# A change to a kernel

A Trainium2 kernel in Tile. Each change is traced through the code before it is run; then its result is given, and at the end why.

## The inputs

From the reference program:

~~~python
D_MODEL = 2048
BATCH = 1
SEQ = 256
DEPTH = 4
N_MIXERS = 3
PLE_DIM = 256
EPS = 1e-6
NEG = -1e30
BIG = 1e4
SB_HEADS = 16
SB_HEAD_DIM = D_MODEL // SB_HEADS
SB_WIDTH = SB_HEADS * SB_HEAD_DIM
SB_QBLOCK = 128
NSA_HEADS = 16
NSA_KV_GROUPS = 4
NSA_HEAD_DIM = D_MODEL // NSA_HEADS
NSA_WIDTH = NSA_HEADS * NSA_HEAD_DIM
NSA_CMP_LEN = 32
NSA_CMP_STRIDE = 16
NSA_SEL_LEN = 64
NSA_SEL_TOPK = 16
NSA_WINDOW = 512
NSA_QBLOCK = 64
NSA_N_BRANCH = 3
NSA_IN_DIM = (NSA_HEADS * NSA_HEAD_DIM + 6 * NSA_KV_GROUPS * NSA_HEAD_DIM
              + NSA_N_BRANCH * NSA_HEADS + NSA_WIDTH)
GM_GROUPS = 16
GM_CHUNK = 128
GM_WIDTH = D_MODEL
GM_GROUP_DIM = GM_WIDTH // GM_GROUPS
N_A = (DEPTH + 2) // 3
N_B = (DEPTH + 1) // 3
N_C = DEPTH // 3
kernel_name = "hybrid_sb_nsa_gmlp_decoder"
_drawn_inputs = setup_inputs
def setup_inputs(seed: int = 0) -> dict:
    key = jax.random.key(seed)
    ks = jax.random.split(key, 24)
    f32 = jnp.float32
    def normal(k, shape, scale):
        return jax.random.normal(k, shape, f32) * scale
    Dh = NSA_HEAD_DIM
    return {
        "x": normal(ks[0], (BATCH, SEQ, D_MODEL), 1.0),
        "p": normal(ks[1], (DEPTH, BATCH, SEQ, PLE_DIM), 1.0),
        "norm_g": 1.0 + normal(ks[2], (DEPTH, D_MODEL), 0.02),
        "final_norm_g": 1.0 + normal(ks[3], (D_MODEL,), 0.02),
        "ple_proj": normal(ks[4], (DEPTH, PLE_DIM, D_MODEL), PLE_DIM ** -0.5),
        "ple_gate": normal(ks[5], (DEPTH, D_MODEL, D_MODEL), D_MODEL ** -0.5),
        "sb_w_in": normal(ks[6], (N_A, D_MODEL, 4 * SB_WIDTH), D_MODEL ** -0.5),
        "sb_w_out": normal(ks[7], (N_A, SB_WIDTH, D_MODEL), SB_WIDTH ** -0.5),
        "nsa_w_in": normal(ks[8], (N_B, D_MODEL, NSA_IN_DIM), D_MODEL ** -0.5),
        "nsa_cmp_pos_k": normal(ks[9], (N_B, NSA_CMP_LEN, Dh), 0.1),
        "nsa_cmp_pos_v": normal(ks[10], (N_B, NSA_CMP_LEN, Dh), 0.1),
        "nsa_cmp_k_w1": normal(ks[11], (N_B, NSA_CMP_LEN * Dh, Dh), (NSA_CMP_LEN * Dh) ** -0.5),
        "nsa_cmp_k_w2": normal(ks[12], (N_B, Dh, Dh), Dh ** -0.5),
        "nsa_cmp_v_w1": normal(ks[13], (N_B, NSA_CMP_LEN * Dh, Dh), (NSA_CMP_LEN * Dh) ** -0.5),
        "nsa_cmp_v_w2": normal(ks[14], (N_B, Dh, Dh), Dh ** -0.5),
        "nsa_w_out": normal(ks[15], (N_B, NSA_WIDTH, D_MODEL), NSA_WIDTH ** -0.5),
        "gm_w_in": normal(ks[16], (N_C, D_MODEL, 3 * GM_WIDTH), D_MODEL ** -0.5),
        "gm_v_norm_g": 1.0 + normal(ks[17], (N_C, GM_WIDTH), 0.02),
        "gm_w_s": normal(ks[18], (N_C, GM_GROUPS, GM_CHUNK, GM_CHUNK), GM_CHUNK ** -0.5),
        "gm_b_s": 1.0 + normal(ks[19], (N_C, GM_GROUPS, GM_CHUNK), 0.1),
        "gm_w_out": normal(ks[20], (N_C, GM_WIDTH, D_MODEL), GM_WIDTH ** -0.5),
    }
def setup_inputs(seed=0):
    import zlib
    import numpy as np
    out = dict(_drawn_inputs(seed))
    spreads = {}
    factors = {'norm_g': 3.312,
     'final_norm_g': 2.936,
     'nsa_cmp_pos_k': 8.0,
     'nsa_cmp_pos_v': 3.666,
     'gm_v_norm_g': 8.0}
    for name, (base, spread) in spreads.items():
        noise = np.random.default_rng([zlib.crc32(name.encode()), seed]).standard_normal(out[name].shape)
        drawn = base * np.exp(spread * noise) if base else spread * noise
        out[name] = __import__('jax').numpy.asarray(drawn.astype(out[name].dtype))
    for name, factor in factors.items():
        out[name] = (out[name] * factor).astype(out[name].dtype)
    return out
~~~

## The kernel

This version passes the check below.

~~~python
from contextlib import ExitStack
import numpy as np
import concourse.bass as bass
import concourse.tile as tile
from concourse import mybir
from concourse._compat import with_exitstack
F32 = mybir.dt.float32
F32R = mybir.dt.float32r
AF = mybir.ActivationFunctionType
ALU = mybir.AluOpType
AX = mybir.AxisListType
P = 128
D = 2048
S = 256
KT = D // P
DEPTH = 4
EPS = 1e-6
HD = 128
H = 16
G = 4
NCMP = 15
CMP_LEN = 32
CMP_STRIDE = 16
SCALE = HD ** -0.5
BIG = 1e30
SLOPES = [float(s) for s in np.exp2(-8.0 * np.arange(1, H + 1) / H).astype(np.float32)]
LNEXP = "natural_log_exp_and_others"
EXP = "exp_and_others"
FINAL_G, VNORM_G = DEPTH, DEPTH + 1
RAW_BUFS = 3
SPLIT_AHEAD = 3
LEAD = 4
class Trunk:
    def __init__(self, ctx, tc, a, out):
        self.tc, self.nc, self.a, self.out = tc, tc.nc, a, out
        ec = ctx.enter_context
        self.const = ec(tc.tile_pool(name="const", bufs=1))
        self.wp = ec(tc.tile_pool(name="wp", bufs=1))
        self.tmp = ec(tc.tile_pool(name="tmp", bufs=2))
        self.acc = ec(tc.tile_pool(name="acc", bufs=3, space=bass.MemoryType.PSUM))
        self.pp = ec(tc.tile_pool(name="pp", bufs=1, space=bass.MemoryType.PSUM))
        ec(tc.manual_schedule())
        self.steps, self.units, self.bg, self.urgent = [], [], [], []
        self.before_load, self.before_cut, self.after_cut = {}, {}, {}
        c = self.const
        self.x = c.tile([P, KT, S], F32, name="x")
        self.act = [c.tile([P, KT, 2, S], F32R, name=f"act{i}") for i in range(2)]
        self.ssq = c.tile([P, S], F32, name="ssq")
        self.pools = []
        self.psplit = c.tile([P, 2, 2, S], F32R, name="psplit")
    def bank(self, tag):
        return self.pp.tile([P, 512], F32, tag=tag, name=f"ps_{tag}")
    def split(self, hi, lo, src, scale=None):
        nc = self.nc
        if scale is None:
            nc.scalar.activation(hi, src, AF.Copy)
            nc.vector.tensor_sub(lo, src, hi.bitcast(F32))
        else:
            nc.scalar.activation(hi, src, AF.Copy, scale=scale)
            nc.vector.scalar_tensor_tensor(lo, src, scale, hi.bitcast(F32), op0=ALU.mult,
                                           op1=ALU.subtract)
    def stacked(self, out, src, row):
        self.nc.scalar.activation(out, src, AF.Copy)
        r = slice(row, row + 32)
        self.nc.vector.tensor_sub(out[r], src[r], out[r].bitcast(F32))
    def mm3(self, out, l, r, start=False, stop=False):
        mm = self.nc.tensor.matmul
        mm(out, l[0], r[0], start=start, stop=False, skip_group_check=True)
        mm(out, l[0], r[1], start=False, stop=False, skip_group_check=True)
        mm(out, l[1], r[0], start=False, stop=stop, skip_group_check=True)
    def g_of(self, row, k):
        return self.gv[:, row * KT + k:row * KT + k + 1]
    def hook(self, f):
        self.steps.append((None, f))
    def unit(self, ap, cols, pe, split=True):
        self.steps.append((len(self.units), pe))
        self.units.append((ap, cols, split))
    def load(self):
        raw = self.wp.tile([P, 2, 1024], F32, name="raw", bufs=RAW_BUFS)
        i = self.loaded
        (a, n, _), (b, m, _) = (self.units + [(None, 0, None)])[i:i + 2]
        step = b.offset - a.offset if m and a.tensor.name == b.tensor.name else 0
        if n == m and step > 0 and i not in self.before_load:
            self.nc.sync.dma_start(raw[:, :, :n], bass.AP(tensor=a.tensor, offset=a.offset,
                                                          ap=[[n, P], [step, 2], [1, n]]))
        else:
            for j, (ap, c) in enumerate(((a, n), (b, m))):
                if i + j in self.before_load:
                    self.before_load[i + j]()
                for n, t in enumerate(self.pieces(i + j, c)):
                    if n:
                        self.load_tile(n)
                    self.nc.sync.dma_start(raw[:, j, t], ap[:, t])
        for j in range(2):
            self.raw[i + j] = raw[:, j]
        self.loaded += 2
    def pieces(self, i, cols):
        n = cols // 2 if i == 0 else cols
        return [slice(c, c + n) for c in range(0, cols, n)] if cols else []
    def cut(self):
        _, cols, split = self.units[self.n_cut]
        if self.n_cut in self.before_cut:
            self.before_cut[self.n_cut]()
        raw = self.raw.pop(self.n_cut)
        if split:
            wh = self.wp.tile([P, 1024], F32R, name="wh", bufs=SPLIT_AHEAD + 1)
            wl = self.wp.tile([P, 1024], F32R, name="wl", bufs=SPLIT_AHEAD + 1)
            for n, t in enumerate(self.pieces(self.n_cut, cols)):
                if n:
                    self.cut_tile(n)
                self.split(wh[:, t], wl[:, t], raw[:, t])
            self.ops[self.n_cut] = (wh, wl)
        else:
            self.ops[self.n_cut] = (raw, None)
        if self.n_cut in self.after_cut:
            self.after_cut[self.n_cut]()
        self.n_cut += 1
    def run(self):
        self.raw, self.ops, self.loaded, self.n_cut = {}, {}, 0, 0
        n = len(self.units)
        for i, f in self.steps:
            if i is None:
                f()
                continue
            while self.urgent:
                g = self.urgent.pop(0)
                if next(g, True) is None:
                    self.bg.append(g)
            while self.n_cut <= min(i + SPLIT_AHEAD, n - 1):
                while self.loaded <= min(self.n_cut // 2 * 2 + 2 * RAW_BUFS - 2, n - 1):
                    self.load()
                self.cut()
            self.resume()
            f(*self.ops.pop(i))
    def resume(self):
        self.bg += self.urgent
        self.urgent = []
        for g in list(self.bg):
            try:
                next(g)
            except StopIteration:
                self.bg.remove(g)
    def drain(self):
        while self.bg or self.urgent:
            self.resume()
    def fm(self, w, n, act, post):
        for u in self.fm_units(w, n, act, post):
            self.unit(*u)
    def fm_lead(self, tiles, between=None):
        us = [self.fm_units(*t, bank="A" if i == LEAD - 1 else None)
              for i, t in enumerate(tiles[:LEAD])]
        for h in range(2):
            if h == 1 and between:
                between()
            for u in us:
                self.unit(*u[h])
        for t in tiles[LEAD:]:
            self.fm(*t)
    def fm_units(self, w, n, act, post, joined=False, bank=None):
        st = {}
        def half(hf):
            def pe(wh, wl):
                mm = self.nc.tensor.matmul
                if hf == 0:
                    st["ps"] = (self.bank(bank).rearrange("p (a s) -> p a s", a=2) if bank else
                                self.acc.tile([P, 2, S], F32, name="acc"))
                ps = st["ps"]
                for j in range(8):
                    k = hf * 8 + j
                    if joined:
                        c = slice(j * P, (j + 1) * P)
                        self.mm3(ps[:, 0], (wh[:, c], wl[:, c]), (act[:, k, 0], act[:, k, 1]),
                                 start=k == 0, stop=k == KT - 1)
                        continue
                    mm(ps, wh[:, j * P:(j + 1) * P], act[:, k], start=k == 0, stop=False,
                       skip_group_check=True)
                    mm(ps[:, 0], wl[:, j * P:(j + 1) * P], act[:, k, 0], start=False,
                       stop=k == KT - 1, skip_group_check=True)
                if hf == 1:
                    self.bg.append(post(ps))
            return pe
        return [(w[n, hf], 1024, half(hf)) for hf in range(2)]
    def tm_units(self, w, nb, act, post, banks=None):
        st = {}
        def part(q):
            def pe(wh, wl):
                mm = self.nc.tensor.matmul
                if q == 0:
                    st["ps"] = [self.bank(b) for b in banks] if banks else [
                        self.acc.tile([P, 512], F32, name="acc") for _ in range(2)]
                for i in range(2):
                    ps = st["ps"][i]
                    t = slice(i * P, (i + 1) * P)
                    for j in range(2):
                        k = 2 * q + j
                        w_h, w_l = wh[:, j * 512:(j + 1) * 512], wl[:, j * 512:(j + 1) * 512]
                        mm(ps, act[:, k, 0, t], w_h, start=k == 0, stop=False)
                        mm(ps, act[:, k, 0, t], w_l, start=False, stop=False)
                        mm(ps, act[:, k, 1, t], w_h, start=False, stop=k == KT - 1)
                if q == 7:
                    self.urgent.append(post(st["ps"]))
            return pe
        return [(w[nb, q], 1024, part(q)) for q in range(8)]
    def tm(self, w, nb, act, post):
        for u in self.tm_units(w, nb, act, post):
            self.unit(*u)
    def joined(self, ps, out):
        t = self.tmp.tile([P, S], F32, name="t_lo")
        self.nc.scalar.activation(t, ps[:, 1], AF.Copy)
        self.nc.vector.tensor_add(out, ps[:, 0], t)
    def scaled(self, ps, by, out=None):
        j = self.tmp.tile([P, S], F32, name="t_join")
        self.joined(ps, j)
        out = j if out is None else out
        self.nc.vector.tensor_mul(out, j, by)
        return out
    def constants(self):
        nc, c, a = self.nc, self.const, self.a
        nc.scalar.preload_act_table_set(LNEXP)
        self.gv = c.tile([P, 6 * KT], F32, name="gv")
        nc.scalar.dma_start(self.gv, a["gvec"])
        self.ones = c.tile([P, P], F32, name="ones")
        self.ident = c.tile([P, P], F32, name="ident")
        self.tri = c.tile([P, P], F32R, name="tri")
        self.nones = c.tile([P, P], F32R, name="nones")
        t = self.tmp.tile([P, P], F32, name="tri32", bufs=1)
        nc.vector.memset(self.ones, 1.0)
        nc.vector.memset(t, -1.0)
        nc.vector.tensor_copy(self.nones, t)
        nc.gpsimd.affine_select(t, t, pattern=[[-1, P]], base=0, channel_multiplier=1,
                                compare_op=ALU.is_ge, fill=0.0)
        nc.vector.tensor_copy(self.tri, t)
        nc.gpsimd.affine_select(self.ident, self.ones, pattern=[[-1, P]], base=0,
                                channel_multiplier=1, compare_op=ALU.is_equal, fill=0.0)
    def load_tile(self, k, n=1):
        self.nc.sync.dma_start(self.x[:, k:k + n], self.a["xT"][:, k:k + n])
    def cut_tile(self, k):
        self.split(self.act[0][:, k, 0], self.act[0][:, k, 1], self.x[:, k], self.g_of(0, k))
    def load_x(self):
        nc = self.nc
        def load(q):
            return lambda: self.load_tile(2 * q, 2 if q else 1)
        def cut(q):
            def f():
                for k in range(2 * q, 2 * q + 2 if q else 1):
                    self.cut_tile(k)
            return f
        sums = self.tmp.tile([P, 4, S], F32, name="proj")[:, :2]
        def squares(q):
            def f():
                t = sums
                if q:
                    t = self.bank("AB"[q % 2]).rearrange("p (a b) -> p a b", a=2)
                nc.scalar.activation(t, self.x[:, 2 * q:2 * q + 2], AF.Square)
                if q:
                    nc.vector.tensor_add(sums, sums, t)
                if q == KT // 2 - 1:
                    nc.vector.tensor_add(self.ssq, sums[:, 0], sums[:, 1])
            return f
        for q in range(KT // 2):
            self.before_load[2 * q] = load(q)
            self.before_cut[2 * q] = cut(q)
            self.after_cut[2 * q + 1] = squares(q)
    def square(self, k):
        nc = self.nc
        if k == 0:
            nc.gpsimd.tensor_mul(self.ssq, self.x[:, k], self.x[:, k])
        else:
            sq = self.tmp.tile([P, S], F32, name="sq")
            nc.gpsimd.tensor_mul(sq, self.x[:, k], self.x[:, k])
            nc.gpsimd.tensor_add(self.ssq, self.ssq, sq)
    def rsqrt(self, out, ms, t):
        nc = self.nc
        nc.scalar.activation(t, ms, AF.Ln)
        nc.scalar.activation(out, t, AF.Exp, scale=-0.5)
        nc.vector.tensor_scalar(ms, ms, -0.5, None, op0=ALU.mult)
        nc.vector.tensor_mul(ms, ms, out)
        nc.vector.tensor_mul(ms, ms, out)
        nc.vector.scalar_tensor_tensor(out, ms, 1.5, out, op0=ALU.add, op1=ALU.mult)
    def rstd(self):
        nc = self.nc
        ps = self.bank("E")
        mm = nc.tensor.matmul
        mm(ps[:, :S], self.ones, self.ssq, start=True, stop=True)
        for i in range(2):
            mm(ps[:, S + i:S + i + 1], self.ssq[:, i * P:(i + 1) * P], self.ones[:, :1],
               start=False, stop=True, skip_group_check=True)
        w = S + 2
        ms, t, self.r = (self.tmp.tile([P, S + 2], F32, name=n, bufs=1)
                         for n in ("ms", "ms_t", "rstd"))
        nc.scalar.preload_act_table_set(LNEXP)
        nc.vector.tensor_scalar(ms, ps[:, :w], 1.0 / D, EPS, op0=ALU.mult, op1=ALU.add)
        self.rsqrt(self.r, ms, t)
        self.rb = self.r[:, :S]
        self.rq = self.tmp.tile([P, S], F32, name="rstd_q", bufs=1)
        nc.vector.tensor_scalar(self.rq, self.r[:, :S], SCALE, None, op0=ALU.mult)
    def rt(self, i):
        return self.r[:, S + i:S + i + 1]
    def begin_layer(self, layer, name):
        def f():
            self.close_pools()
            self.mid = self.open_pool(name)
            self.bg.append(gen())
        def gen():
            for _ in range(KT - 2 if layer == 0 else 3):
                yield
            self.rstd()
            p = self.tmp.tile([P, 4, S], F32, name="proj")[:, :2]
            self.nc.sync.dma_start(p, self.a["pT"][layer])
            for _ in range(2 * RAW_BUFS):
                yield
            self.split(self.psplit[:, :, 0], self.psplit[:, :, 1], p)
        self.hook(f)
    def open_pool(self, name):
        stack = ExitStack()
        self.pools.append(stack)
        return stack.enter_context(self.tc.tile_pool(name=name, bufs=1))
    def close_pools(self, keep=0):
        self.drain()
        while len(self.pools) > keep:
            self.pools.pop().close()
    def out_proj(self, w, act_in, act_out, between=None):
        nc = self.nc
        def post_of(n):
            def gen(ps):
                xk = self.x[:, n]
                nc.vector.tensor_add(xk, ps[:, 0], xk)
                nc.vector.tensor_add(xk, ps[:, 1], xk)
                yield
                self.split(act_out[:, n, 0], act_out[:, n, 1], xk)
            return gen
        self.fm_lead([(w, n, act_in, post_of(n)) for n in range(KT)], between)
    def ple(self, layer, act_in, act_out):
        nc, a = self.nc, self.a
        st = {}
        def proj(q):
            def pe(wh, wl):
                ps = [self.bank("A"), self.bank("B")]
                p = self.psplit
                for j in range(4):
                    o = ps[j // 2][:, (j % 2) * S:(j % 2 + 1) * S]
                    for k in range(2):
                        c = slice(k * 512 + j * P, k * 512 + (j + 1) * P)
                        self.mm3(o, (wh[:, c], wl[:, c]), (p[:, k, 0], p[:, k, 1]), start=k == 0,
                                 stop=k == 1)
                def gen():
                    t = self.tmp.tile([P, 4, S], F32, name="proj")
                    for j in range(2):
                        nc.scalar.activation(t[:, 2 * j:2 * j + 2],
                                             ps[j].rearrange("p (a b) -> p a b", a=2), AF.Copy)
                    st["proj"] = t
                    return
                    yield
                self.bg.append(gen())
            return pe
        def post_of(n):
            def gen(ps):
                xk = self.x[:, n]
                sg = self.tmp.tile([P, S], F32, name="sg")
                pr = st["proj"][:, n % 4]
                last = layer + 1 == DEPTH and n + 1 == KT
                if last:
                    self.last = ps, pr
                    return
                self.joined(ps, sg)
                yield
                nc.scalar.activation(sg, sg, AF.Sigmoid)
                nc.vector.tensor_mul(sg, sg, pr)
                nc.vector.tensor_add(xk, xk, sg)
                self.square(n)
                yield
                if layer + 1 < DEPTH:
                    self.split(act_out[:, n, 0], act_out[:, n, 1], xk, self.g_of(layer + 1, n))
                else:
                    nc.scalar.activation(xk, xk, AF.Copy, scale=self.g_of(FINAL_G, n))
            return gen
        def proj_unit(q):
            self.unit(a["ple_proj"][layer, q], 1024, proj(q))
        tiles = [(a["ple_gate"][layer], n, act_in, post_of(n)) for n in range(KT)]
        self.fm_lead(tiles[:3], between=lambda: proj_unit(0))
        self.fm(*tiles[3])
        for q in range(1, 4):
            proj_unit(q)
            for n in range(4 * q, 4 * q + 4):
                last = layer + 1 == DEPTH and n + 1 == KT
                for u in self.fm_units(*tiles[n], joined=last):
                    self.unit(*u)
    def last_norm(self):
        nc = self.nc
        x, m = self.x, self.mid
        xk = x[:, KT - 1]
        ps, pr = self.last
        sg, sq, msh, t, r, eps = (m.tile([P, w], F32, name=n) for n, w in (
            ("gate", S), ("sq", S), ("msh", S), ("ln", S), ("r", S), ("eps", 1)))
        nc.vector.memset(eps, EPS)
        sums, rp = self.bank("E")[:, :S], self.bank("D")
        mm = nc.tensor.matmul
        mm(sums, self.ones, self.ssq, start=True, stop=True)
        nc.scalar.activation(sg, ps[:, 0], AF.Sigmoid)
        nc.scalar.preload_act_table_set(LNEXP)
        nc.vector.tensor_mul(sg, sg, pr)
        nc.vector.tensor_add(xk, xk, sg)
        nc.vector.tensor_mul(sq, xk, xk)
        mm(sums, self.ones, sq, start=False, stop=True, skip_group_check=True)
        nc.scalar.activation(t, sums, AF.Ln, scale=1.0 / D, bias=eps)
        nc.scalar.activation(r, t, AF.Exp, scale=-0.5)
        nc.vector.tensor_scalar(msh, sums, -0.5 / D, -0.5 * EPS, op0=ALU.mult, op1=ALU.add)
        nc.scalar.activation(xk, xk, AF.Copy, scale=self.g_of(FINAL_G, KT - 1))
        nc.vector.tensor_mul(msh, msh, r)
        nc.vector.tensor_mul(msh, msh, r)
        nc.vector.scalar_tensor_tensor(rp[:, :S], msh, 1.5, r, op0=ALU.add, op1=ALU.mult)
        nc.gpsimd.tensor_scalar(t, msh, 1.5, None, op0=ALU.add)
        nc.gpsimd.tensor_mul(t, t, r)
        o = [m.tile([P, n, S], F32, name=f"o{i}") for i, n in enumerate((1, 2, 3, 2, 3, 2, 3))]
        k = 0
        for i, y in enumerate(o):
            n = y.shape[1]
            e, q, by = ((nc.vector, nc.sync, rp[:, :S]), (nc.gpsimd, nc.scalar, t))[i in (1, 5)]
            e.tensor_mul(y, x[:, k:k + n], by[:, None].to_broadcast([P, n, S]))
            q.dma_start(self.out[:, k:k + n], y)
            k += n
    def sb(self, layer, j, act_in, act_out):
        nc, a = self.nc, self.a
        w = a["sb_qkz"][j]
        st = {}
        W = S + P
        v_bufs = 2 if layer == 0 else 1
        def v_post(hg):
            def gen(ps):
                v = self.mid.tile([P, 2, 512], F32R, name="v", bufs=v_bufs)
                v1 = self.mid.tile([P, 512], F32, name="v1", bufs=v_bufs)
                self.split(v[:, 0], v[:, 1], ps[0], self.rt(0))
                nc.scalar.activation(v1, ps[1], AF.Copy, scale=self.rt(1))
                st["v", hg] = v, v1
                return
                yield
            return gen
        def qk_post(h, which):
            def gen(ps):
                n = S if which == "q" else P
                t = self.mid.tile([P, S], F32, name=which + "32", bufs=2)
                self.scaled(ps, self.rq if which == "q" else self.rb, t)
                yield
                o = self.mid.tile([P, 2, n], F32R, name=which, bufs=2)
                self.split(o[:, 0], o[:, 1], t[:, :n])
                st[which, h] = o, t
                if which == "k":
                    yield
                    yield
                    yield from attend(h)
            return gen
        def clear(t):
            d = t.rearrange("p (a b) -> p a b", b=P)[:, 0:3:2]
            nc.gpsimd.affine_select(d, d, pattern=[[0, 2], [1, P]], base=-1,
                                    channel_multiplier=-1, compare_op=ALU.is_ge, fill=0.0)
        def attend(h):
            mm = nc.tensor.matmul
            (q, q32), (k, k32) = st.pop(("q", h)), st.pop(("k", h))
            z = self.bank("AB"[h % 2])
            zf, zl, zd = z[:, :S], z[:, S:W], z[:, P:S]
            self.mm3(zf, (k[:, 0], k[:, 1]), (q[:, 0], q[:, 1]), start=True, stop=True)
            mm(zl, k32[:, P:], q32[:, P:], start=False, stop=True, skip_group_check=True)
            yield
            sp = self.mid.tile([P, W], F32, name="e32", bufs=2)
            nc.vector.tensor_scalar(sp, z[:, :W], 40.0, None, op0=ALU.min)
            nc.scalar.activation(sp, sp, AF.Exp)
            nc.scalar.activation(sp, sp, AF.Ln, bias=1.0)
            nc.vector.tensor_max(sp, z[:, :W], sp)
            clear(sp)
            yield
            s2 = self.mid.tile([P, 2, W], F32R, name="s2")
            self.split(s2[:, 0], s2[:, 1], sp)
            yield
            yield
            for b in range(2):
                mm(z[:, :W], self.tri, s2[:, b], start=False, stop=False, skip_group_check=True)
                mm(zd, self.nones, s2[:, b, S:], start=False, stop=b == 1, skip_group_check=True)
            t = self.mid.tile([P, W], F32, name="e32", bufs=2)
            al = self.mid.tile([P, 2, S], F32R, name="al")
            yield
            nc.scalar.activation(t, z[:, :W], AF.Exp)
            clear(t)
            yield
            self.split(al[:, 0], al[:, 1], t[:, :S])
            yield
            yield
            v, v1 = st["v", h // 4]
            d = slice((h % 4) * HD, (h % 4 + 1) * HD)
            o = self.bank("CD"[h % 2])
            self.mm3(o[:, :S], (v[:, 0, d], v[:, 1, d]), (al[:, 0], al[:, 1]), start=True)
            mm(o[:, P:S], v1[:, d], t[:, S:], start=False, stop=True, skip_group_check=True)
            yield
            self.head_out(st, h, o[:, :S], 2)
        self.begin_layer(layer, f"sb{j}")
        nz = 0
        for hg, n_z in enumerate((4, 4, 1, 7)):
            if layer == 0 and hg == 0:
                for us in zip(*(self.tm_units(a["sb_v"][j], i, act_in, v_post(i), b)
                                for i, b in enumerate((None, "CD")))):
                    for u in us:
                        self.unit(*u)
            elif layer or hg > 1:
                self.tm(a["sb_v"][j], hg, act_in, v_post(hg))
            for h in range(4 * hg, 4 * hg + 4):
                self.fm(w, h, act_in, qk_post(h, "q"))
                self.fm(w, KT + h, act_in, qk_post(h, "k"))
            for _ in range(n_z):
                self.fm(w, 2 * KT + nz, act_in, self.z_post(st, nz, act_out))
                nz += 1
        self.out_proj(a["sb_w_out"][j], act_out, act_in, self.gated(st, 4))
    def head_out(self, st, h, src, bufs):
        if h % 4 == 0:
            st["o", h // 4] = self.mid.tile([P, 4, S], F32, name="o", bufs=bufs)
        self.nc.scalar.activation(st["o", h // 4][:, h % 4], src, AF.Copy)
        st["done", h] = True
    def z_post(self, st, h, act_out):
        nc = self.nc
        def gen(ps):
            hg = h // 4
            if h % 4 == 0:
                st["z", hg] = self.mid.tile([P, 4, S], F32, name="zg", bufs=1)
            z = st["z", hg]
            self.scaled(ps, self.rb, z[:, h % 4])
            if h % 4 < 3:
                return
            while not all(st.get(("done", 4 * hg + i)) for i in range(4)):
                yield
            o = st["o", hg]
            nc.scalar.activation(z, z, AF.Silu)
            nc.scalar.preload_act_table_set(LNEXP)
            for i in range(0, 4, 2):
                if hg < 3:
                    yield
                k = slice(4 * hg + i, 4 * hg + i + 2)
                nc.vector.tensor_mul(o[:, i:i + 2], o[:, i:i + 2], z[:, i:i + 2])
                self.split(act_out[:, k, 0], act_out[:, k, 1], o[:, i:i + 2])
            st["gated", hg] = True
        return gen
    def gated(self, st, n):
        def f():
            while not all(st.get(("gated", i)) for i in range(n)):
                self.resume()
        return lambda: self.hook(f)
    def nsa(self, layer, act_in, act_out):
        nc, a = self.nc, self.a
        w, wt = a["nsa_fm"], a["nsa_tm"]
        mm = nc.tensor.matmul
        st = {}
        def begin():
            m = self.mid
            st["k3"] = m.tile([P, 2, 2, S], F32R, name="k3")
            st["v3"] = m.tile([P, 2, S], F32R, name="v3")
            st["v1"] = m.tile([P, 2, 512], F32, name="v1")
            st["kc"] = m.tile([P, G, NCMP], F32, name="kc")
            st["vc"] = m.tile([P, G * HD], F32R, name="vc")
            st["pc3"] = [m.tile([P, 2, 4, 32], F32, name=f"pc3{i}") for i in range(2)]
            for t in st["pc3"]:
                nc.gpsimd.memset(t, 0.0)
            st["gate"] = m.tile([P, 2, 3, H], F32, name="gate")
            st["d1"] = m.tile([P, S], F32, name="d1")
            st["dc"] = m.tile([P, 2, NCMP], F32, name="dc")
            for t, pat, base in ((st["d1"], [[1, S]], -P),
                                 (st["dc"], [[-P, 2], [CMP_STRIDE, NCMP]], CMP_LEN - 1)):
                nc.gpsimd.iota(t, pattern=pat, base=base, channel_multiplier=-1,
                               allow_small_or_imprecise_dtypes=True)
                nc.gpsimd.affine_select(t, t, pattern=[[-s, n] for s, n in pat], base=-base,
                                        channel_multiplier=1, compare_op=ALU.is_ge, fill=-BIG)
            st["d0"] = st["d1"][:, P:]
            st["valid"] = m.tile([P, 1], F32, name="valid")
            nc.gpsimd.affine_select(st["valid"], self.ones[:, :1], pattern=[[0, 1]],
                                    base=-(CMP_LEN - 1), channel_multiplier=1,
                                    compare_op=ALU.is_ge, fill=0.0)
            c = st["c"] = self.open_pool("cmp")
            st["raw"] = [c.tile([P, G, S], F32, name=f"raw{b}") for b in range(2)]
            st["pos"] = [c.tile([P, CMP_LEN], F32, name=f"pos{b}") for b in range(2)]
            st["w2"] = [c.tile([P, HD], F32, name=f"w2{b}") for b in range(2)]
            st["h3"] = c.tile([P, G, 4, 32], F32, name="h3")
            nc.gpsimd.memset(st["h3"], 0.0)
            for b, s in enumerate("kv"):
                nc.sync.dma_start(st["pos"][b], a[f"pos_{s}"])
                nc.sync.dma_start(st["w2"][b], a[f"nsa_cmp_{s}_w2"][0])
        def keys(g):
            t = 4 * g + 4
            return (act_out[:, t], act_out[:, t + 1]) if g < 3 else (st["k3"][:, 0], st["k3"][:, 1])
        def values(g):
            t = act_out[:, 4 * g + 6] if g < 3 else st["v3"]
            return t[:, 0], t[:, 1]
        def cmp_post(b, g):
            def gen(ps):
                t = st["raw"][b]
                self.scaled(ps, self.rb, t[:, g])
                if g == G - 1:
                    x = st["c"].tile([P, CMP_LEN, G, NCMP], F32, name="win")
                    st["win", b] = x
                    half = CMP_STRIDE
                    for i in range(CMP_LEN // half):
                        src = t[:, :, i * half:i * half + NCMP * half].rearrange(
                            "p g (c l) -> p l g c", l=half)
                        ps_ = st["pos"][b][:, i * half:(i + 1) * half]
                        for g2 in range(G):
                            nc.vector.tensor_add(
                                x[:, i * half:(i + 1) * half, g2], src[:, :, g2],
                                ps_[:, :, None].to_broadcast([P, half, NCMP]))
                return
                yield
            return gen
        def cmp_unit(b, q):
            def pe(raw, _):
                if q == 0:
                    st["cps", b] = self.bank("AB"[b])
                ps = st["cps", b]
                n = G * NCMP
                for j in range(8):
                    l = 8 * q + j
                    mm(ps[:, :n], raw[:, j * P:(j + 1) * P],
                       st["win", b][:, l].rearrange("p g c -> p (g c)"), start=l == 0,
                       stop=l == CMP_LEN - 1)
                if q == 3:
                    self.bg.append(cmp_gen(b, ps))
            return pe
        def cmp_gen(b, ps):
            n = G * NCMP
            if b == 0:
                h = st["c"].tile([P, n], F32, name="cmp_h")
                nc.scalar.activation(h, ps[:, :n], AF.Gelu)
            else:
                h3 = st["h3"]
                h = ps[:, :n].rearrange("p (g c) -> p g c", g=G)
                for i in range(3):
                    nc.scalar.activation(h3[:, :, i, :NCMP], h, AF.Gelu)
            nc.scalar.preload_act_table_set(EXP)
            yield
            yield
            yield
            o = self.bank("C")
            if b == 0:
                mm(o[:, :n], st["w2"][0], h, start=True, stop=True)
                nc.vector.tensor_copy(st["kc"].rearrange("p g c -> p (g c)"), o[:, :n])
            else:
                for g in range(G):
                    mm(o[:, g * HD:(g + 1) * HD], h3[:, g].rearrange("p i c -> p (i c)"),
                       st["w2"][1], start=g == 0, stop=g == G - 1, skip_group_check=True)
                self.stacked(st["vc"], o, 64)
        def k_post(b, g):
            def gen(ps):
                t = self.scaled(ps, self.rb)
                yield
                hi, lo = keys(g)
                self.split(hi[:, b], lo[:, b], t)
            return gen
        def v_post(b):
            def gen(ps):
                d = slice(b * HD, (b + 1) * HD)
                n = 3 * HD
                self.split(act_out[:, 6:KT:4, 0, d], act_out[:, 6:KT:4, 1, d],
                           ps[0][:, :n].rearrange("p (g d) -> p g d", g=3), self.rt(0))
                self.split(st["v3"][:, 0, d], st["v3"][:, 1, d], ps[0][:, n:], self.rt(0))
                nc.scalar.activation(st["v1"][:, b], ps[1], AF.Copy, scale=self.rt(1))
                return
                yield
            return gen
        def gate_unit(wh, wl):
            n = 3 * H
            ps = self.acc.tile([P, 2, S], F32, name="acc")
            for k in range(KT):
                c = slice(k * n, (k + 1) * n)
                mm(ps[:n], wh[:, c], act_in[:, k], start=k == 0, stop=False,
                   skip_group_check=True)
                mm(ps[:n, 0], wl[:, c], act_in[:, k, 0], start=False, stop=k == KT - 1,
                   skip_group_check=True)
            self.bg.append(gate_post(ps))
        def gate_post(ps):
            n = 3 * H
            t = st["c"].tile([n, S], F32, name="g_lo")
            e = st["c"].tile([n, S], F32, name="g")
            nc.scalar.activation(t, ps[:n, 1], AF.Copy)
            nc.vector.tensor_add(e, ps[:n, 0], t)
            nc.vector.tensor_mul(e, e, self.rb[:n])
            nc.scalar.activation(e, e, AF.Exp, scale=-1.0)
            nc.vector.tensor_scalar(e, e, 1.0, None, op0=ALU.add)
            yield
            yield
            ps = self.bank("D")
            for i in range(2):
                nc.tensor.transpose(ps[:, i * n:(i + 1) * n], e[:, i * P:(i + 1) * P],
                                    self.ident[:n, :n])
            g = st["gate"].rearrange("p i b h -> p (i b h)")
            nc.vector.reciprocal(g, ps[:, :2 * n])
            nc.vector.tensor_scalar(st["gate"][:, 0, 0], st["gate"][:, 0, 0], st["valid"], None,
                                    op0=ALU.mult)
        def to_heads():
            self.close_pools(keep=1)
            self.mid = self.open_pool("heads")
        def q_post(h):
            def gen(ps):
                q = self.mid.tile([P, S], F32, name="q")
                self.scaled(ps, self.rq, q)
                yield
                qs = self.mid.tile([P, 2, S], F32R, name="qs")
                self.split(qs[:, 0], qs[:, 1], q)
                yield
                yield
                yield from attend(h, q, qs)
            return gen
        def z_post(h):
            def gen(ps):
                z = self.mid.tile([P, S], F32, name="z", bufs=3)
                th = self.mid.tile([P, S], F32, name="th")
                self.scaled(ps, self.rb, z)
                yield
                nc.scalar.activation(th, z, AF.Tanh, scale=0.5)
                yield
                nc.gpsimd.tensor_mul(th, th, z)
                nc.gpsimd.tensor_add(z, z, th)
                while ("o", h) not in st:
                    yield
                o = st["o", h]
                nc.gpsimd.tensor_mul(o, o, z)
                yield
                self.split(act_out[:, h, 0], act_out[:, h, 1], o)
                st["gated", h] = True
            return gen
        def attend(h, q, qs):
            g = h // (H // G)
            m = self.mid
            sa, sb = self.bank("A"), self.bank("B")
            kh, kl = keys(g)
            self.mm3(sa.rearrange("p (b s) -> p b s", b=2), (qs[:, 0, P:], qs[:, 1, P:]), (kh, kl),
                     start=True, stop=True)
            self.mm3(sb[:, :S].rearrange("p (b s) -> p b s", b=2), (qs[:, 0, :P], qs[:, 1, :P]),
                     (kh[:, :, :P], kl[:, :, :P]), start=True)
            for i in range(2):
                mm(sb[:, S + i * NCMP:S + (i + 1) * NCMP], q[:, i * P:(i + 1) * P], st["kc"][:, g],
                   start=False, stop=i == 1, skip_group_check=True)
            p1 = m.tile([P, 2, S], F32, name="p1", bufs=2)
            p0 = m.tile([P, 2, P], F32, name="p0", bufs=2)
            pc = m.tile([P, 2, NCMP], F32, name="pc", bufs=2)
            mx = m.tile([P, 2, 3], F32, name="mx")
            sm = m.tile([P, 2, 3], F32, name="sm")
            srcs = ((p1, st["d1"][:, None].to_broadcast([P, 2, S]),
                     sa.rearrange("p (b s) -> p b s", b=2), mx[:, 1, 1:]),
                    (p0, st["d0"][:, None].to_broadcast([P, 2, P]),
                     sb[:, :S].rearrange("p (b s) -> p b s", b=2), mx[:, 0, 1:]),
                    (pc, st["dc"],
                     sb[:, S:S + 2 * NCMP].rearrange("p (b s) -> p b s", b=2), mx[:, :, 0]))
            yield
            for t, d, s, _ in srcs:
                nc.vector.scalar_tensor_tensor(t, d, SLOPES[h], s, op0=ALU.mult, op1=ALU.add)
            for t, _, _, x in srcs:
                nc.vector.tensor_reduce(x, t, op=ALU.max, axis=AX.X, negate=True)
            parts = []
            for b in range(2):
                parts.append((p1[:, b], 1, b + 1))
                parts.append((p0[:, b], 0, b + 1))
                parts.append((pc[:, b], b, 0))
            yield
            for t, i, b in parts:
                nc.scalar.activation(t, t, AF.Exp, bias=mx[:, i, b:b + 1],
                                     accum_out=sm[:, i, b:b + 1])
            yield
            nc.vector.reciprocal(sm, sm)
            nc.vector.tensor_mul(sm, sm, st["gate"][:, :, :, h])
            pc3 = st["pc3"][h % 2]
            for t, i, b in parts:
                if b == 0:
                    nc.vector.tensor_scalar(pc3[:, i, :3, :NCMP],
                                            t[:, None].to_broadcast([P, 3, NCMP]),
                                            sm[:, i, b:b + 1], None, op0=ALU.mult)
                else:
                    nc.vector.tensor_scalar(t, t, sm[:, i, b:b + 1], None, op0=ALU.mult)
            yield
            yield
            pt = m.tile([P, 2, 2, S], F32R, name="pt")
            pt1 = m.tile([P, 2, P], F32, name="pt1")
            ptc = m.tile([P, S], F32R, name="ptc")
            pss = []
            for b in range(2):
                ps = self.bank("CD"[b])
                for n, (s, o) in enumerate(((p0[:, b], slice(0, P)), (p1[:, b, :P], slice(P, S)),
                                            (p1[:, b, P:], slice(S, S + P)))):
                    nc.tensor.transpose(ps[:, o], s, self.ident)
                nc.tensor.transpose(ps[:, S + P:], pc3[:, b].rearrange("p i c -> p (i c)"),
                                    self.ident)
                pss.append(ps)
            yield
            yield
            for b, ps in enumerate(pss):
                t = slice(b * P, (b + 1) * P)
                self.stacked(ptc[:, t], ps[:, S + P:], 32)
                self.split(pt[:, 0, b], pt[:, 1, b], ps[:, :S])
                nc.scalar.activation(pt1[:, b], ps[:, S:S + P], AF.Copy)
            yield
            yield
            d = slice(g * HD, (g + 1) * HD)
            o = self.bank("E")
            vh, vl = values(g)
            mm(o[:, :S], st["vc"][:, d], ptc, start=True, stop=False, skip_group_check=True)
            for b in range(2):
                e = slice(b * HD, (b + 1) * HD)
                self.mm3(o[:, :S], (vh[:, e], vl[:, e]), (pt[:, 0, b], pt[:, 1, b]))
                mm(o[:, P:S], st["v1"][:, b, d], pt1[:, b], start=False, stop=b == 1,
                   skip_group_check=True)
            yield
            t = m.tile([P, S], F32, name="o", bufs=5)
            nc.scalar.activation(t, o[:, :S], AF.Copy, scale=0.5)
            st["o", h] = t
        def cmp_units(b):
            for q in range(4):
                self.unit(a["cmp_w1"][b, q], 1024, cmp_unit(b, q), split=False)
        self.begin_layer(layer, "nsa")
        self.hook(begin)
        def k_tile(b, g):
            self.fm(w, 24 + 4 * b + g, act_in, k_post(b, g))
        def cmp_tiles(b):
            for g in range(G):
                self.fm(w, 16 + 4 * b + g, act_in, cmp_post(b, g))
        self.tm(wt, 0, act_in, v_post(0))
        cmp_tiles(0)
        self.tm(wt, 1, act_in, v_post(1))
        cmp_units(0)
        cmp_tiles(1)
        self.unit(a["nsa_g"], KT * 3 * H, gate_unit)
        k_tile(0, 0)
        cmp_units(1)
        k_tile(1, 0)
        k_tile(0, 1)
        self.hook(to_heads)
        z = iter(range(H))
        fill = [(1, 1), (0, 2), (1, 2), None, None, (0, 3), None, None, None, (1, 3)] + [None] * 11
        for h in range(H):
            self.fm(w, h, act_in, q_post(h))
            for f in fill[h:h + 1] if h + 1 < H else fill[h:]:
                if f:
                    k_tile(*f)
                else:
                    n = next(z)
                    self.fm(w, 32 + n, act_in, z_post(n))
        self.out_proj(a["nsa_w_out"], act_out, act_in, self.gated(st, H))
    def gmlp(self, layer, act_in, act_out):
        nc, a = self.nc, self.a
        mm = nc.tensor.matmul
        st = {}
        def begin():
            m = self.mid
            st["v"] = m.tile([P, 2, D], F32, name="v")
            st["ws"] = m.tile([P, H, P], F32, name="ws")
            st["b"] = m.tile([P, H, P], F32, name="b")
            st["ss"] = m.tile([P, 2, 4], F32, name="ss")
            nc.sync.dma_start(st["ws"], a["gm_wsT"])
            b = a["gm_b_s"]
            nc.sync.dma_start(st["b"], bass.AP(tensor=b.tensor, offset=b.offset,
                                               ap=[[0, P], [P, H], [1, P]]))
            nc.gpsimd.affine_select(st["ws"], st["ws"], pattern=[[0, H], [1, P]], base=0,
                                    channel_multiplier=-1, compare_op=ALU.is_ge, fill=0.0)
        def v_post(nb):
            def gen(ps):
                for i in range(2):
                    v = st["v"][:, i, nb * 512:(nb + 1) * 512]
                    nc.scalar.activation(v, ps[i], AF.Gelu, scale=self.rt(i))
                for i in range(2):
                    v = st["v"][:, i, nb * 512:(nb + 1) * 512]
                    sq = self.mid.tile([P, 512], F32, name="vsq", bufs=1)
                    nc.scalar.activation(sq, v, AF.Square, accum_out=st["ss"][:, i, nb:nb + 1])
                if nb == 3:
                    ms = self.mid.tile([P, 2], F32, name="vms")
                    t = self.mid.tile([P, 2], F32, name="vt")
                    r = self.mid.tile([P, 2], F32, name="vr")
                    nc.vector.tensor_reduce(ms, st["ss"], op=ALU.add, axis=AX.X)
                    nc.vector.tensor_scalar(ms, ms, 1.0 / D, EPS, op0=ALU.mult, op1=ALU.add)
                    nc.scalar.preload_act_table_set(LNEXP)
                    self.rsqrt(r, ms, t)
                    for i in range(2):
                        nc.vector.tensor_scalar(st["v"][:, i], st["v"][:, i], r[:, i:i + 1], None,
                                                op0=ALU.mult)
                return
                yield
            return gen
        def u_post(n):
            def gen(ps):
                if n % 4 == 0:
                    st["u", n // 4] = self.mid.tile([P, 4, S], F32, name="u", bufs=2)
                u = st["u", n // 4][:, n % 4]
                self.scaled(ps, self.rb, u)
                yield
                nc.scalar.activation(u, u, AF.Gelu)
                yield
                yield
                o = self.bank("AB"[n % 2])
                for i in range(2):
                    mm(o[:, i * P:(i + 1) * P], st["v"][:, i, n * P:(n + 1) * P], st["ws"][:, n],
                       start=i == 0, stop=i == 1, skip_group_check=True)
                yield
                y = self.tmp.tile([P, S], F32, name="sg")
                nc.vector.scalar_tensor_tensor(
                    y.rearrange("p (i t) -> p i t", i=2),
                    o[:, :S].rearrange("p (i t) -> p i t", i=2), self.g_of(VNORM_G, n),
                    st["b"][:, n][:, None].to_broadcast([P, 2, P]), op0=ALU.mult, op1=ALU.add)
                nc.vector.tensor_mul(u, u, y)
            return gen
        def z_post(n):
            def gen(ps):
                z = self.tmp.tile([P, S], F32, name="sg")
                u = st["u", n // 4][:, n % 4]
                self.scaled(ps, self.rb, z)
                yield
                nc.scalar.activation(z, z, AF.Silu)
                nc.vector.tensor_mul(z, z, u)
                yield
                self.split(act_out[:, n, 0], act_out[:, n, 1], z)
            return gen
        self.begin_layer(layer, "gmlp")
        self.hook(begin)
        for nb in range(4):
            self.tm(a["gm_v"], nb, act_in, v_post(nb))
        for b in range(4):
            for n in range(4 * b, 4 * b + 4):
                self.fm(a["gm_uz"], n, act_in, u_post(n))
            for n in range(4 * b, 4 * b + 4):
                self.fm(a["gm_uz"], KT + n, act_in, z_post(n))
        self.out_proj(a["gm_w_out"], act_out, act_in)
    def build(self):
        self.constants()
        self.load_x()
        for layer in range(DEPTH):
            a0, a1 = self.act[layer % 2], self.act[1 - layer % 2]
            if layer % 3 == 0:
                self.sb(layer, layer // 3, a0, a1)
            elif layer % 3 == 1:
                self.nsa(layer, a0, a1)
            else:
                self.gmlp(layer, a0, a1)
            self.ple(layer, a0, a1)
        self.run()
        self.close_pools()
        self.mid = self.open_pool("end")
        self.last_norm()
        self.close_pools()
@with_exitstack
def trunk_kernel(ctx: ExitStack, tc: tile.TileContext, a, out):
    Trunk(ctx, tc, a, out).build()
def _fm(w):
    n = w.shape[1] // P
    return np.ascontiguousarray(w.reshape(2, 8, P, n, P).transpose(3, 0, 2, 1, 4)).reshape(
        n, 2, P, 1024)
def _tm(w):
    n = w.shape[1] // 512
    return np.ascontiguousarray(w.reshape(8, 2, P, n, 512).transpose(3, 0, 2, 1, 4)).reshape(
        n, 8, P, 1024)
def _col(g):
    return g.reshape(KT, P).T
def _arrays(i):
    r = {}
    r["xT"] = i["x"][0].T.reshape(KT, P, S).transpose(1, 0, 2)
    r["pT"] = i["p"][:, 0].transpose(0, 2, 1).reshape(DEPTH, 2, P, S).transpose(0, 2, 1, 3)
    r["gvec"] = np.concatenate(
        [_col(g) for g in i["norm_g"]] + [_col(i["final_norm_g"]), _col(i["gm_v_norm_g"][0])], 1)
    w = i["sb_w_in"]
    r["sb_qkz"] = np.stack([np.concatenate([_fm(x[:, :2 * D]), _fm(x[:, 3 * D:])]) for x in w])
    r["sb_v"] = np.stack([_tm(x[:, 2 * D:3 * D]) for x in w])
    r["sb_w_out"] = np.stack([_fm(x) for x in i["sb_w_out"]])
    r["ple_gate"] = np.stack([_fm(x) for x in i["ple_gate"]])
    r["ple_proj"] = i["ple_proj"].reshape(DEPTH, 2, P, 4, 512).transpose(0, 3, 2, 1, 4).reshape(
        DEPTH, 4, P, 1024)
    w = i["nsa_w_in"][0]
    o = np.cumsum([0, D, 512, 512, 512, 512, 512, 512, 3 * H, D]).tolist()
    c = [w[:, s:e] for s, e in zip(o, o[1:])]
    r["nsa_fm"] = np.concatenate([_fm(c[n]) for n in (0, 1, 2, 3, 5, 8)])
    r["nsa_tm"] = np.concatenate([_tm(c[n]) for n in (4, 6)])
    r["nsa_g"] = c[7].reshape(KT, P, 3 * H).transpose(1, 0, 2).reshape(P, KT * 3 * H)
    r["cmp_w1"] = np.stack([i[f"nsa_cmp_{s}_w1"][0].reshape(4, 8, P, HD).transpose(0, 2, 1, 3)
                            .reshape(4, P, 1024) for s in "kv"])
    for s in "kv":
        r[f"pos_{s}"] = i[f"nsa_cmp_pos_{s}"][0].T
        r[f"nsa_cmp_{s}_w2"] = i[f"nsa_cmp_{s}_w2"]
    r["nsa_w_out"] = _fm(i["nsa_w_out"][0])
    w = i["gm_w_in"][0]
    r["gm_uz"] = np.concatenate([_fm(w[:, :D]), _fm(w[:, 2 * D:])])
    r["gm_v"] = _tm(w[:, D:2 * D])
    r["gm_wsT"] = i["gm_w_s"][0].transpose(2, 0, 1)
    r["gm_b_s"] = i["gm_b_s"][0]
    r["gm_w_out"] = _fm(i["gm_w_out"][0])
    return {k: np.ascontiguousarray(v) for k, v in r.items()}
def kernel(**inputs):
    import concourse.bacc as bacc
    from concourse.bass_utils import run_bass_kernel_spmd
    nc = bacc.Bacc("TRN2", target_bir_lowering=False, num_devices=1)
    arrays, aps = {}, {}
    for name, v in _arrays({k: np.asarray(v) for k, v in inputs.items()}).items():
        arrays[f"in_{name}"] = v
        aps[name] = nc.dram_tensor(f"in_{name}", v.shape, mybir.dt.from_np(v.dtype),
                                   kind="ExternalInput").ap()
    out = nc.dram_tensor("out_T", (P, KT, S), F32, kind="ExternalOutput").ap()
    with tile.TileContext(nc) as tc:
        trunk_kernel(tc, aps, out)
    r = run_bass_kernel_spmd(nc, [arrays], core_ids=[0])
    got = np.asarray(r.results[0]["out_T"])
    return np.ascontiguousarray(got.transpose(2, 1, 0)).reshape(1, S, D)
~~~

## The check

Each version is built for the chip and then run in the instruction-level simulator with its race detector on. The run must end, and the outputs must be finite and agree with the reference within bounds. A version can fail by a data race, a semaphore race, a deadlock, NaN or inf, wrong values, a read of memory that it has not written, or a refusal by the build. The simulator fills memory that was never written with NaN and refuses most reads of bytes that still belong to an earlier tile. Tile gives a tile its slot at its first write; tiles of one tag take their slots in the order in which the code first writes them, while other ready work may be reordered; a deadlock over slots is found when the kernel is built.

## Change 1, to the kernel above

~~~diff
--- before.py
+++ after.py
@@ -493,7 +493,7 @@
             self.head_out(st, h, o[:, :S], 2)
         self.begin_layer(layer, f"sb{j}")
         nz = 0
-        for hg, n_z in enumerate((4, 4, 1, 7)):
+        for hg, n_z in enumerate((4, 4, 0, 8)):
             if layer == 0 and hg == 0:
                 for us in zip(*(self.tm_units(a["sb_v"][j], i, act_in, v_post(i), b)
                                 for i, b in enumerate((None, "CD")))):
@@ -783,7 +783,8 @@
                                     self.ident)
                 pss.append(ps)
             yield
-            yield
+            if h + 1 < H:
+                yield
             for b, ps in enumerate(pss):
                 t = slice(b * P, (b + 1) * P)
                 self.stacked(ptc[:, t], ps[:, S + P:], 32)
~~~

### Trace

1. Hunk one (`sb`) changes the z counts from `(4, 4, 1, 7)` to `(4, 4, 0, 8)`. It moves z tile 8 behind heads 12 to 15 and touches tags `zg`, `o`, `v`, `v1`, the `acc` banks and the unit spacing. Hunk two (`nsa` `attend`) drops one `yield` for h = 15, between the transposes into banks C and D and the copies into `ptc`, `pt`, `pt1`.

2. Coverage of z: the counts sum to 16, so `nz` runs 0-3, 4-7, none, 8-15. Index `2 * KT + nz` ends at 47, inside the 48 tiles of `sb_qkz`. All four `("gated", i)` keys are still set. Closed.

3. Could `zg` (bufs=1) be rewritten for group 3 before group 2 is read? Heads 8-11 are done by the time z11 posts. Its generator then yields twice, and the third resume finishes group 2. The z12 generator sits behind it in `bg` and writes only after that. Tag `o` (bufs=2) holds groups 2 and 3 together, with no group 4. Closed.

4. What else did z8 space out? Its two units stood between head 11's k tile and `self.tm(a["sb_v"][j], 3, ...)`. `v_bufs = 2 if layer == 0 else 1`, so in layer 3 the tile `v` of group 3 takes the only slot, which group 2's `v` holds until head 11 has read it. In layer 0 the slot taken is group 1's, long since read.

5. Let U be the second half-unit of head 11's k tile. Its generator is appended in U's `f`, and each later unit resumes it once. By hand: resume 1 `scaled`; 2 split of k; 3 nothing; 4 z matmuls; 5 `e32` exp, ln, max, clear; 6 split into `s2`; 7 nothing; 8 the `self.tri` and `self.nones` matmuls; 9 `nc.scalar.activation(t, z[:, :W], AF.Exp)`; 10 `self.split(al[:, 0], al[:, 1], t[:, :S])`; 11 nothing; 12 `self.mm3(o[:, :S], (v[:, 0, d], v[:, 1, d]), ...)` and the `v1` matmul; 13 `head_out`.

6. After the change the eight `tm` units are U+1 to U+8, giving resumes 1 to 8. Unit U+8 does `self.urgent.append(post(st["ps"]))`. At U+9, `run` first executes `while self.urgent: ... next(g, True)`, before any cut and before `self.resume()`. So `v_post(3)` is emitted between resumes 8 and 9 of head 11.

7. `v_post(3)` opens with `self.split(v[:, 0], v[:, 1], ps[0], self.rt(0))`, whose first instruction is a ScalarE activation into the new `v`. It needs the slot, so it waits for resume 12's matmuls on the old `v`. Those read `al`, which comes from the ScalarE exp of resume 9 and copy of resume 10. Both stand behind the blocked activation on ScalarE, whose queue the Trainium skill (PSUM page) states is strict FIFO. The cycle is: v_post activation, release of old `v`, head 11's matmul, `al`, ScalarE exp, v_post activation.

8. Does the same count condemn the passing version? There the z8 units are U+1 and U+2, and `tm` runs U+3 to U+10. `v_post` falls between resumes 10 and 11, so `al` is already emitted. Only TensorE work stands before resume 12: unit U+11's matmuls, whose `wh`/`wl` were cut three units ahead. The accumulator they need is the third `acc` slot, freed by z8's `scaled`. Bank D was released by head 9. TensorE gets through and ScalarE unblocks. Ten resumes suffice and eight do not, so the constant is resolved.

9. Could the ScalarE work of resume 9 be placed ahead of the blocked activation? `ec(tc.manual_schedule())` is entered at construction. Its body is not printed; taken by name, it keeps each engine in code order, which leaves the cycle closed. A reordering scheduler could escape, so some doubt remains there. Group boundaries 0-1 and 1-2 keep four z tiles, hence 16 resumes, and are clear.

10. Hunk two: for head 15 the copies of `ps` come one resume earlier, still after the transposes in code and ordered by tile dependencies. Head 14's read of `pt` and `ptc` in its `E` matmuls was emitted at least two resumes earlier, since heads are four units apart and the last offset shrinks by only one. Banks C and D keep their users. `("o", 15)` is set sooner, and z15 waits on that key. Closed, timing only.

11. Ranking: one fault, in layer 3 at the `v` slot for group 3, independent of data, and found when slots are assigned. The second hunk adds nothing. The forecast is a slot deadlock reported at build time, with code order under the manual schedule as the one assumption.

Verdict before the run: it deadlocks (chance of passing: 10 in 100).

### Result

The version deadlocked.

~~~text
DeadlockException: Deadlock detected!
Tile v_18185 (needed by I-18187, InstActivation from kernel.py::59) is waiting for a slot of tag 'v' (without tag= or offset=, a tile's tag is its name) of pool 'sb1' (bufs=1); all of that tag's slots are held by v_17511.
Tile raw_18239 (needed by I-18240, InstDMACopy from kernel.py::84) is waiting for a slot of tag 'raw' (without tag= or offset=, a tile's tag is its name) of pool 'wp' (bufs=3); all of that tag's slots are held by raw_18091, raw_18140, raw_18190.
Tile acc_18251 (needed by I-18252, InstMatmult from kernel.py::175) is waiting for a slot of tag 'acc' (without tag= or offset=, a tile's tag is its name) of pool 'acc' (bufs=3); all of that tag's slots are held by acc_18003, acc_18004, acc_18200.
If the tiles on a line above must be live at the same time, raise bufs= for their tag or give some of them another tag.
  line 994, in kernel: with tile.TileContext(nc) as tc:
~~~

## Trying a fix

Steps 4 to 8 found this fault. In pool 'sb1' (bufs=1), v_18185 waits on v_17511, held for head 11 behind the same ScalarE activation, I-18187. A second `v` slot cuts the cycle and keeps the `(4, 4, 0, 8)` order; the `raw` and `acc` waits likely only follow it.

~~~diff
--- before.py
+++ after.py
@@ -425,5 +425,5 @@
         st = {}
         W = S + P
-        v_bufs = 2 if layer == 0 else 1
+        v_bufs = 2
         def v_post(hg):
             def gen(ps):
~~~

With two slots, group 3's `v` in layer 3 takes the slot of group 1, whose last reader is head 7, so ScalarE is free to reach head 11's exp. Layer 0 runs the same order with two slots. The new cost is 6 KiB per partition in `sb1`; that pool then has the tags and sizes of `sb0`, which fits. A later fault hidden by the deadlock, near z tile 8 or the end of layer 3, is the remaining risk and a small one. Chance of passing: 92 in 100.

The patched version passed the check.

The run confirms that a second slot removes the deadlock and that the larger `sb1` fits; the patched version was not run on a chip. The patch cures the fault for the check. It keeps both hunks, removes a wait instead of adding one, and gives up only SBUF space in layer 3. The run took both hunks together, so the dropped `yield` passed only in that company, and the forecast's later fault did not appear.

## Why change 1 failed

The deciding rule is the slot limit that the message reports: a new tile of a tag with one slot waits until the last reader of the old one is done. On an in-order engine, nothing that this reader needs may stand behind that wait. The strict FIFO of ScalarE comes from the Trainium skill's PSUM page. Before the change, z tile 8's two units gave head 11 ten resumes, so the split into `al` was already issued.

On a chip. The build stops while the instructions are being ordered, so no program exists and nothing reaches a chip.

The trace in hindsight. The forecast of the trace was right. Steps 5 to 7 decided it, and step 8's ten resumes for the passing order recount correctly.

Step 10 is false in "at least two resumes earlier". Head 14's `E` matmuls come at its resume 13. Head 15's copies move from its resume 11 to 10, which is 14 on head 14's count, so the gap is one resume. The step's conclusion still holds, since the code order is kept and the patched version passes with this hunk in it.

Step 9 rested on the name `manual_schedule`, whose body is not printed. The result settles that no reordering escaped the cycle here. The trace named no second fault, and none showed.

To carry over. When filler units between a tile's last reader and the writer that needs its slot are removed, count the generator resumes left. Check that no step the last reader needs stands behind the new writer on its in-order engine, or behind an instruction on another in-order engine that waits for that writer.
